# A change to a kernel

A Trainium2 kernel in Tile. Each change is traced through the code before it is run; then its result is given, and at the end why.

## The inputs

From the reference program:

~~~python
D_MODEL = 1024
BATCH = 1
SEQ = 512
DEPTH = 1
GRID_W = 64
CTX_LEN = 256
NA_HEADS = 8
NA_HEAD_DIM = 64
NA_WIDTH = NA_HEADS * NA_HEAD_DIM
NA_KH = 8
NA_KW = 16
NA_QB_W = 16
NA_KB_W = NA_QB_W + NA_KW
NA_NCB = GRID_W // NA_QB_W
HG_HEADS = 4
HG_DK = 128
HG_WIDTH = HG_HEADS * HG_DK
HG_CHUNK = 64
MIX_WIDTH = NA_WIDTH + HG_WIDTH
IN_COLS = 3 * NA_WIDTH + 5 * HG_WIDTH
PEER_HEADS = 8
PEER_NKEYS = 128
PEER_EXPERTS = PEER_NKEYS * PEER_NKEYS
PEER_TOPK = 16
PEER_DQ = 256
PEER_BLOCK = 128
N_MOD = 6
EPS = 1e-6
SB_HEADS = 8
SB_HEAD_DIM = 64
SB_WIDTH = SB_HEADS * SB_HEAD_DIM
MLA_HEADS = 8
MLA_NOPE_DIM = 64
MLA_ROPE_DIM = 32
MLA_V_DIM = 64
MLA_Q_RANK = 384
MLA_KV_RANK = 256
MLA_WIDTH = MLA_HEADS * MLA_V_DIM
MLA_QK_DIM = MLA_NOPE_DIM + MLA_ROPE_DIM
Q_BLOCK = 128
ROPE_BASE = 10000.0
SPLITS = (SB_WIDTH, SB_WIDTH, SB_WIDTH, SB_WIDTH,
          MLA_Q_RANK, MLA_KV_RANK, MLA_ROPE_DIM, MLA_WIDTH,
          D_MODEL, D_MODEL)
IN_WIDTH = int(sum(SPLITS))
def setup_inputs(seed=0):
    out = dict(first_inputs(seed))
    for name, value in second_inputs(seed + 1).items():
        if name != "x":
            out[name + "_2"] = value
    return out
def setup_inputs(seed=0):
    import zlib
    import numpy as np
    out = dict(_drawn_inputs(seed))
    spreads = {}
    factors = {'ctx': 2.833,
     'b_mod': 5.407,
     'norm1': 5.118,
     'norm2': 3.796,
     'na_rpb': 8.0,
     'hg_lb': 5.201,
     'hg_norm': 6.613,
     'b_ada_2': 8.0,
     'norm_gain_2': 8.0,
     'q_norm_gain_2': 8.0,
     'w_uq_2': 6.682,
     'kv_norm_gain_2': 8.0,
     'w_ukv_2': 3.224,
     'w_branch_b_2': 3.332,
     'final_norm_gain_2': 2.773}
    for name, (base, spread) in spreads.items():
        noise = np.random.default_rng([zlib.crc32(name.encode()), seed]).standard_normal(out[name].shape)
        drawn = base * np.exp(spread * noise) if base else spread * noise
        out[name] = jnp.asarray(drawn.astype(out[name].dtype))
    for name, factor in factors.items():
        out[name] = (out[name] * factor).astype(out[name].dtype)
    return out
~~~

## The kernel

This version passes the check below. Parts that the changes do not touch are left out, as marked.

~~~python
import math
from contextlib import ExitStack
import numpy as np
import concourse.bass as bass
import concourse.tile as tile
from concourse import mybir
from concourse.masks import make_identity
F32 = mybir.dt.float32
I32 = mybir.dt.int32
U32 = mybir.dt.uint32
AF = mybir.ActivationFunctionType
OP = mybir.AluOpType
AX = mybir.AxisListType
PSUM = bass.MemoryType.PSUM
P = 128
T = 512
L = 256
TC = T + L
D = 1024
KT = D // P
NB = T // P
EPS = 1e-6
NEG = -1e30
GW = 256
NA_W = ((0, 2), (0, 3), (1, 3), (2, 2))
def _cols(w, width=GW):
    k, n = w.shape
    return w.reshape(k // P, P, n // width, width).transpose(2, 1, 0, 3).reshape(n // width, P, (k // P) * width)
def _pcol(v):
    v = v.reshape(-1, v.shape[-1])
    return v.reshape(v.shape[0], -1, P).transpose(2, 0, 1).reshape(P, -1)
def _na_index():
    idx = []
# ... lines 34 to 38 left out
        r2 = np.arange(8)[None, :, None]
# ... lines 40 to 52 left out
def layout(i):
# ... lines 54 to 93 left out
    rope[64:, 0] = np.tile(inv, 4)
    rope[64:, 1] = np.tile(np.concatenate([-np.ones(16), np.ones(16)]), 2)
# ... lines 96 to 104 left out
    f["smask"] = np.concatenate([t >= s, t < s], axis=1).astype(np.float32)
    return {k: np.ascontiguousarray(v) for k, v in f.items()}
F32R = mybir.dt.float32r
DRAM = bass.MemoryType.DRAM
BF16 = mybir.dt.bfloat16
NDENSE = 3
NS = 6
NSP = 88
PRE = 52
GEN = 3
GR = 1
G0 = 4
G1 = G0 + GR * 4 * NDENSE
BORDER = (3, 0, 1, 2)
NLIST = 8
HOLD = (34, 44, 51)
LAST = 4
MOD_ORDER = (0, 5, 1, 6, 2, 7, 3, 4)
EARLY = 3
NAB = 3
def program(tc, a, out, tap=None):
    nc = tc.nc
    V, S, G, PE, DMA = nc.vector, nc.scalar, nc.gpsimd, nc.tensor, nc.sync
    top = ExitStack()
    def pool(es, name, bufs=1, space=None, side=None):
        kw = dict(name=name, bufs=bufs)
        if space is not None:
            kw["space"] = space
        if side is not None:
            kw["side"] = side
        if space is not DRAM:
            kw["reuse_waits"] = "tile"
        return es.enter_context(tc.tile_pool(**kw))
    def raw(t, off, dims):
        return bass.AP(tensor=t.tensor, offset=t.offset + off, ap=[t.ap[0]] + [list(d) for d in dims])
    def dbg(name, t):
        if tap is not None and name in tap:
            DMA.dma_start(tap[name], t)
# ... lines 143 to 145 left out
    ident = cp.tile([P, P], F32, name="ident")
    make_identity(nc, ident)
    ones = cp.tile([P, 2], F32, name="ones")
    V.memset(ones, 1.0)
    mhalf = cp.tile([P, 1], F32, name="mhalf")
    V.memset(mhalf, -0.5)
    vecs = cp.tile([P, 125], F32, name="vecs")
    n1T, ng2T, bmT, baT, qgT, kgT, lbT, n2T, nfT = (
        vecs[:, x:y] for x, y in ((0, 8), (8, 16), (16, 64), (64, 88), (88, 91), (91, 93), (93, 109), (109, 117), (117, 125)))
    cs = cp.tile([P, KT, 3], F32, name="cs")
# ... lines 156 to 158 left out
    def mm(ps, lhs, rhs, first=True, last=True):
        last_mm[0] = PE.matmul(ps, lhs, rhs, start=first, stop=last)
    class Split:
        def __init__(self, hi, lo):
            self.hi, self.lo = hi, lo
    class Chunks:
        def __init__(self, n):
            self.t = [None] * n
        def __getitem__(self, ix):
            return self.t[ix[1]][:, ix[2]]
    def split(src, hi, lo, ehi=None, elo=None):
        (ehi or S.copy)(hi, src)
        (elo or V.tensor_tensor)(lo, src, hi.bitcast(F32), op=OP.subtract)
    def wload(name, j, k=KT):
        his, los = [], []
        for k0 in range(0, k, 4):
            n = min(4, k - k0)
            r = wpool["w"].tile([P, 4, GW], F32, name="wr")[:, :n, :]
            DMA.dma_start(r.rearrange("p k n -> p (k n)"), a[name][j][:, k0 * GW:(k0 + n) * GW])
            hi = wpool["w"].tile([P, 4, GW], F32R, name="wh")[:, :n, :]
            lo = wpool["w"].tile([P, 4, GW], F32R, name="wl")[:, :n, :]
            split(r, hi, lo)
            his += [hi[:, i, :] for i in range(n)]
            los += [lo[:, i, :] for i in range(n)]
        return Split(his, los)
    def proj_T(ps, w, m0, m, x, n0, n, k=KT):
        ms, ns = slice(m0, m0 + m), slice(n0, n0 + n)
        for kt in range(k):
            mm(ps[:m, :n], w.hi[kt][:, ms], x.hi[:, kt, ns], kt == 0, False)
            mm(ps[:m, :n], w.hi[kt][:, ms], x.lo[:, kt, ns], False, False)
            mm(ps[:m, :n], w.lo[kt][:, ms], x.hi[:, kt, ns], False, kt == k - 1)
    def proj_N(ps, x, t0, w, n=GW, k=KT):
        ts = slice(t0, t0 + P)
        for kt in range(k):
            mm(ps[:, :n], x.hi[:, kt, ts], w.hi[kt][:, :n], kt == 0, False)
            mm(ps[:, :n], x.hi[:, kt, ts], w.lo[kt][:, :n], False, False)
            mm(ps[:, :n], x.lo[:, kt, ts], w.hi[kt][:, :n], False, kt == k - 1)
    def rsqrt_mean(dst, ss, n):
        w = ss.shape[-1]
        V.tensor_scalar(dst, ss, 1.0 / n, EPS, op0=OP.mult, op1=OP.add)
        G.tensor_tensor(dst, dst, mhalf.to_broadcast([P, w]), op=OP.pow)
    def rstd_of(src, scr):
        ss = sm.tile([P, 1], F32, name="ss")
        S.activation(scr, src, AF.Square, accum_out=ss)
        r = sm.tile([P, 1], F32, name="rstd")
        rsqrt_mean(r, ss, D)
        return r
    cvec = cp.tile([P, 3 * KT + 32], F32, name="cvec")
# ... lines 207 to 211 left out
    pick = cp.tile([P, 32], F32, name="pick")
    V.reduce_sum(pick, ident.rearrange("p (g c) -> p c g", g=4), axis=AX.X)
    modT = cp.tile([P, 9, KT], F32, name="modT")
    def gemv_rows(ps, w, k0):
        for i in range(4):
            mm(ps[32 * i:32 * i + 32, :], cvec[:, 3 * (k0 + i):3 * (k0 + i) + 32], w[:, i, :], k0 == 0, k0 == 4)
    def gemv_T(pl, ps_pool, wname, part, v, slot, bias, tag="pm", share=False):
        for h2 in range(2):
            ps = ps_pool.tile([P, 512], F32, name=tag)
            for h in range(2):
                hf = 2 * h2 + h
                for k0 in (0, 4):
                    w = wpool["w"].tile([P, 4, GW], F32, name="wr") if share else pl.tile([P, 4, GW], F32, name="wg", bufs=2)
                    DMA.dma_start(w.rearrange("p k n -> p (k n)"), a[wname][4 * part + hf][:, k0 * GW:(k0 + 4) * GW])
                    gemv_rows(ps[:, h * GW:(h + 1) * GW], w, k0)
            row = pl.tile([P, 512], F32, name="row", bufs=1)
            S.copy(row, ps)
            ps = ps_pool.tile([P, 512], F32, name=tag)[:, :KT].rearrange("p (k o) -> p k o", o=2)
# ... lines 230 to 232 left out
    def bcast(ps_pool, dst, colT):
        for hf in range(2):
            ps = ps_pool.tile([P, 512], F32, name="pm")
            for k in range(4):
                mm(ps[:, k * P:(k + 1) * P], colT[:, 4 * hf + k:4 * hf + k + 1].to_broadcast([P, P]), ident)
            S.copy(dst[:, hf * 512:(hf + 1) * 512], ps)
    def to_hT(srcs, x, off, A_, B_, tp, stg):
        n = len(srcs) * P
        for kt in range(KT):
            ps = tp.tile([P, 512], F32, name="tp")
            for j, s_ in enumerate(srcs):
                PE.transpose(ps[:, j * P:(j + 1) * P], s_[:, kt * P:(kt + 1) * P], ident)
            t = stg.tile([P, 512], F32, name="hf", bufs=2)
            S.activation(t[:, :n], ps[:, :n], AF.Identity, bias=B_[:, kt:kt + 1], scale=A_[:, kt:kt + 1])
            split(t[:, :n], x.hi[:, kt, off:off + n], x.lo[:, kt, off:off + n], V.tensor_copy, V.tensor_tensor)
    eY = ExitStack()
    yp = pool(eY, "yT", side="right")
    yT = yp.tile([P, KT, T], F32, name="yT")
    class Turns:
        def __init__(self, *pools):
            self.pools, self.n = pools, 0
        def tile(self, *args, **kw):
            self.n += 1
            return self.pools[self.n % len(self.pools)].tile(*args, **kw)
# ... lines 257 to 263 left out
    hT = Split(hp.tile([P, KT, TC], F32R, name="hTh"), hp.tile([P, KT, TC], F32R, name="hTl"))
    with ExitStack() as es:
        st = pool(es, "stage", 2)
        pg = pool(es, "pg", 1, PSUM)
        xs = []
        mrow = st.tile([P, 2 * D], F32, name="mrow", bufs=1)
        for i, j in enumerate(MOD_ORDER):
            if 1 <= i <= NB:
                t = st.tile([P, D], F32, name="xin", bufs=4)
                DMA.dma_start(t, a["x"][(i - 1) * P:i * P, :])
                xs.append(t)
            ps = pg.tile([P, 512], F32, name=f"pg{i % 2}")
            for k0 in (0, 4):
                w = st.tile([P, 4, GW], F32, name="wm", bufs=6)
# ... lines 278 to 280 left out
        for b in range(2):
            t = st.tile([P, D], F32, name="cin", bufs=2)
            DMA.dma_start(t, a["ctx"][b * P:(b + 1) * P, :])
            xs.append(t)
        pt = pg.tile([P, 2 * KT, 2], F32, name="pt")
        for j in range(2 * KT):
            mm(pt[:, j, :], mrow[:, j * P:(j + 1) * P], pick[:, 0:2])
        mx = [cp.tile([P, 2 * KT], F32, name=f"mx{v}") for v in range(2)]
# ... lines 289 to 291 left out
        for t in xs:
            scr = st.tile([P, D], F32, name="scr", bufs=2)
# ... lines 294 to 297 left out
    cosT = cp.tile([P, T], F32, name="cosT")
    with ExitStack() as eh:
        st = pool(eh, "ropes", 1)
        po32 = st.tile([P, T], I32, name="po32")
        DMA.dma_start(po32[64:P], a["pos"].to_broadcast([64, T]))
        rp = st.tile([P, 2], F32, name="rp")
        DMA.dma_start(rp, a["rope"])
        ang = st.tile([P, T], F32, name="ang")
# ... lines 306 to 309 left out
        PIB = 3.1415925
        for lo_, hi_, sh in ((96, P, 0.0), (64, 96, 0.25)):
            nf = st.tile([P, T], F32, name="nf")[lo_:hi_]
            ni = st.tile([P, T], I32, name="ni")[lo_:hi_]
# ... lines 314 to 329 left out
    kT = kvp.tile([P, 4, TC], F32, name="kT")
    vp = kvp.tile([P, 6, 512], F32, name="vp")
    lb0 = cp.tile([P, 8], F32, name="lb0")
    lb1 = cp.tile([P, 8], F32, name="lb1")
    z0, z1 = lbT[:, 0:8], lbT[:, 8:16]
    lm = sm.tile([P, 8], F32, name="lbm")
# ... lines 336 to 344 left out
    with ExitStack() as es:
        gp = pool(es, "gla")
        g2 = pool(es, "gla2", 2)
        lev = gp.tile([P, 7, P], I32, name="lev")
# ... lines 349 to 351 left out
        for p in range(2):
            Fs = [g2.tile([P, 2, TC], F32, name="F") for _ in range(2)]
            for d in range(2):
                w = wload("w_in", 8 + 2 * d + p)
                for h in range(2):
                    F_ = Fs[h]
                    for n0, n in ((0, T), (T, L)):
                        ps = pm.tile([P, 512], F32, name="pm")
# ... lines 360 to 365 left out
            for h in range(2):
                ps = pm.tile([P, 512], F32, name="pm")
                proj_T(ps, w, h * P, P, hT, 0, T)
                Qr = g2.tile([P, T], F32, name="Qr")
# ... lines 370 to 372 left out
            vn = gp.tile([P, 6, GW], F32, name="vn")
            w = wload("w_in", 12 + p)
            for t in range(6):
                ps = pm.tile([P, 512], F32, name="pm")
                proj_N(ps, hT, t * P, w)
                S.copy(vn[:, t, :], ps[:, :GW])
            hgnB = gp.tile([P, GW], F32, name="hgnB")
            DMA.dma_start(hgnB, a["hgn"][:, p * GW:(p + 1) * GW].to_broadcast([P, GW]))
            gs = gp.tile([P, NB, GW], F32, name="gs")
            w = wload("w_in", 14 + p)
            for t in range(NB):
                ps = pm.tile([P, 512], F32, name="pm")
# ... lines 385 to 388 left out
            for h in range(2):
                F_, Qr = Fs[h], Qrs[h]
                vh = vn[:, :, h * P:(h + 1) * P]
                K_ = g2.tile([P, 2, TC], F32, name="K")
                Q_ = g2.tile([P, 2, T], F32, name="Q")
# ... lines 394 to 396 left out
                A_ = g2.tile([P, NB, P], F32, name="A")
                K0 = g2.tile([P, T], F32, name="Kx")
                V.tensor_add(K0, K_[:, 0, :T], K_[:, 1, :T])
                ps = pA.tile([P, NB, P], F32, name="pA")
# ... lines 401 to 405 left out
                for k in range(7):
                    h_ = 1 << k
                    b2 = 2 * h_
                    Kx = g2.tile([P, T], F32, name="Kx")
# ... lines 410 to 413 left out
                    ps = pA.tile([P, NB, P], F32, name="pA")
# ... lines 415 to 423 left out
                    tn = gp.tile([P, 2, nt // 2], F32, name=f"tot{k}")
# ... lines 425 to 429 left out
                St = gp.tile([P, 2, NB, P], F32, name="St")
                for d in range(2):
                    chunks = [4, 5] + ([0, 1, 2] if d == 0 else [3, 2, 1])
                    kn = g2.tile([P, 5, P], F32, name="kn")
                    ps = pA.tile([P, NB, P], F32, name="pA")
                    ps2 = pA.tile([P, NB, P], F32, name="pA")
# ... lines 436 to 439 left out
                    ps = pA.tile([P, NB, P], F32, name="pA")
# ... lines 441 to 449 left out
                ss = sm.tile([P, NB], F32, name="hss")
                rs = sm.tile([P, NB], F32, name="hrs")
                scr = gp.tile([P, P], F32, name="hscr")
                po = pO.tile([P, NB, P], F32, name="pO")
# ... lines 454 to 461 left out
                yn = gp.tile([P, NB, P], F32, name="yn")
                for c in range(NB):
                    V.scalar_tensor_tensor(yn[:, c, :], po[:, c, :], rs[:, c:c + 1], gs[:, c, h * P:(h + 1) * P], op0=OP.mult, op1=OP.mult)
                ps = tp.tile([P, 512], F32, name="tp")
# ... lines 466 to 468 left out
    def vproj(j):
        w = wload("w_in", 4 + j)
        cs_ = slice(j * GW, (j + 1) * GW)
        for t in range(6):
            ps = pm.tile([P, 512], F32, name="pm")
# ... lines 474 to 477 left out
            vt = kvp.tile([P, GW], F32, name="vt", bufs=2)
# ... lines 479 to 483 left out
    def kproj(j):
        w = wload("w_in", 2 + j)
        for m in range(2):
            ps = pm.tile([P, 512], F32, name="pm")
            proj_T(ps, w, m * P, P, hT, 0, T)
            S.copy(kT[:, 2 * j + m, :T].rearrange("p (b r c) -> p b r c", r=8, c=16), ps.rearrange("p (r b c) -> p b r c", b=4, c=16))
            ps = pm.tile([P, 512], F32, name="pm")
            proj_T(ps, w, m * P, P, hT, T, L)
            S.copy(kT[:, 2 * j + m, T:], ps[:, :L])
# ... lines 493 to 496 left out
    with ExitStack() as es:
# ... lines 498 to 500 left out
        qT = np_.tile([P, 4, T], F32, name="qT")
        def qproj(j):
            w = wload("w_in", j)
            for m in range(2):
                ps = pm.tile([P, 512], F32, name="pm")
                proj_T(ps, w, m * P, P, hT, 0, T)
                S.mul(qT[:, 2 * j + m, :].rearrange("p (b r c) -> p b r c", r=8, c=16), ps.rearrange("p (r b c) -> p b r c", b=4, c=16), 0.125)
# ... lines 508 to 513 left out
        HH = [slice(0, 64), slice(64, P)]
        for hp2 in range(4):
            pv = pV.tile([P, 4, P], F32, name="pv")
            sums = n2.tile([P, 8], F32, name="sums")
            bts = []
            for hh in range(2):
                bt = n2.tile([P, 2304], F32, name="nab", bufs=NAB)
                DMA.dma_start(bt, a["nab"][2 * hp2 + hh])
                bts.append(bt)
            for qb in (0, 1, 3, 2):
# ... lines 524 to 527 left out
                pss = [pS.tile([P, 1024], F32, name="pS") for _ in range(2)]
# ... lines 529 to 532 left out
                for hh in range(2):
                    sc = n2.tile([P, 640], F32, name="sc", bufs=4)
                    mx_ = sm.tile([P, 1], F32, name="mx")
# ... lines 536 to 538 left out
                    pT = n2.tile([P, 5, P], F32, name="pT", bufs=4)
                    gw = 4 if nk == 2 else 3
                    for g0 in range(0, nk + 2, gw):
                        m = min(gw, nk + 2 - g0)
                        pt = tp.tile([P, 512], F32, name="tp")
# ... lines 544 to 554 left out
            rs_ = pm.tile([P, 512], F32, name="pm")
# ... lines 556 to 558 left out
            rn = n2.tile([P, T], F32, name="rn")
# ... lines 560 to 564 left out
            if hp2 < 3:
                part = 2 + hp2
                gemv_T(gv, pm, "w_mod", part, 0, part, bmT[:, part * 8:part * 8 + 8])
        V.scalar_tensor_tensor(modT[:, 4, :], modT[:, 4, :], 1.0, n2T, op0=OP.add, op1=OP.mult)
    dbg("yT", yT)
    eH.close()
    ND = NDENSE
    nd = ND * P
    dpx = pool(top, "dramx", 1, DRAM)
    x1d = dpx.tile([NB, P, D], F32, name="x1d")
# ... lines 575 to 577 left out
    h2T = Split(hq.tile([P, KT, T], F32R, name="h2h"), hq.tile([P, KT, T], F32R, name="h2l"))
    eM = ExitStack()
    dp = pool(eM, "dram", 1, DRAM)
    gd = dp.tile([32, P, ND * 4, P], F32, name="gd")
    sd = dp.tile([NSP, P, ND * P], F32, name="sd")
    mp = pool(eM, "mid")
    gt2T = modT[:, 5, :]
    h2g = {b: mp.tile([P, D], F32, name=f"h2_{b}") for b in range(ND, NB)}
    idx = {b: mp.tile([P, P], I32, name=f"idx{b}") for b in range(ND, NB)}
    gate = {b: mp.tile([P, P], F32, name=f"gate{b}") for b in range(ND, NB)}
    selT = [mp.tile([P, 3, P], F32, name=f"selT{b}") for b in range(ND)]
    ior = mp.tile([P, P], F32, name="ior")
    def h2_of(b, x):
        t = h2g[b] if b in h2g else st.tile([P, D], F32, name="h2t")
        r = rstd_of(x, t)
        V.scalar_tensor_tensor(t, x, r, A2, op0=OP.mult, op1=OP.mult)
        V.tensor_add(t, t, B2)
        c0 = b * P
        for g in range(2):
            ps = tp.tile([P, 512], F32, name="tp").rearrange("p (k c) -> p k c", k=4)
            for k in range(4):
                kt = 4 * g + k
                PE.transpose(ps[:, k, :], t[:, kt * P:(kt + 1) * P], ident)
            hi, lo = (x_[:, 4 * g:4 * g + 4, c0:c0 + P] for x_ in (h2T.hi, h2T.lo))
            S.copy(hi, ps)
            V.tensor_tensor(lo, ps, hi.bitcast(F32), op=OP.subtract)
    sbuf = pool(eM, "sbufS", NS)
    pS = pool(eM, "pS3", 2, PSUM)
    with ExitStack() as es:
        st = pool(es, "stage2", 2)
        tp = pool(es, "tp2a", 2, PSUM)
        pm = pool(es, "pm2a", 3, PSUM)
        A2 = st.tile([P, D], F32, name="A2", bufs=1)
        B2 = st.tile([P, D], F32, name="B2", bufs=1)
        yS = Split(st.tile([P, KT, T], F32R, name="yh", bufs=1), st.tile([P, KT, T], F32R, name="yl", bufs=1))
        gt1 = st.tile([P, D], F32, name="gt1", bufs=1)
        bcast(pm, gt1, modT[:, 2, :])
        xt = [st.tile([P, D], F32, name=f"x{b}", bufs=1) for b in range(NB)]
# ... lines 616 to 619 left out
        for j in range(4):
# ... lines 621 to 625 left out
            for b in range(NB):
                ps = pm.tile([P, 512], F32, name="pm")
                proj_N(ps, yS, b * P, w)
                t = st.tile([P, GW], F32, name="t1")
# ... lines 630 to 636 left out
    def s_part(e, elo=None):
        u_ = wpool["w"].tile([P, KT, P], F32, name="wr")
        DMA.dma_start(u_.rearrange("p a b -> p (a b)"), a["uT"][e])
        hi = wpool["w"].tile([P, KT, P], F32R, name="wh")
        lo = wpool["w"].tile([P, KT, P], F32R, name="wl")
        split(u_, hi, lo, S.copy, elo)
        ps = pS.tile([P, 512], F32, name="pS3")
        for kt in range(KT):
            mm(ps[:, :nd], hi[:, kt, :], h2T.hi[:, kt, :nd], kt == 0, False)
            mm(ps[:, :nd], hi[:, kt, :], h2T.lo[:, kt, :nd], False, False)
            mm(ps[:, :nd], lo[:, kt, :], h2T.hi[:, kt, :nd], False, kt == KT - 1)
        r = sbuf.tile([P, nd], F32, name="S")
        S.activation(r, ps[:, :nd], AF.Gelu)
        return r
    for e in range(EARLY):
        DMA.dma_start(sd[e], s_part(e, V.tensor_tensor))
    ug = pool(eM, "uvg", 1)
    nfB = ug.tile([P, D], F32, name="nfB")
    DMA.dma_start(nfB, a["rows"][0:1, :].to_broadcast([P, D]))
    S.activation(nfB, nfB, AF.Square)
    gt2 = ug.tile([P, D], F32, name="gt2")
    acc = {b: ug.tile([P, D], F32, name=f"pacc{b}") for b in range(ND, NB)}
    eU = ExitStack()
    up = pool(eU, "uv", 4)
    ux = pool(eU, "uvx", 1)
    dts = {b: ux.tile([P, P], F32, name=f"dts{b}") for b in range(ND, NB)}
    for b in acc:
        V.memset(acc[b], 0.0)
    GRP = 2
    def gather(b, j0):
        tl = []
        for j in range(j0, j0 + GRP):
            uv = up.tile([P, 2 * D], F32, name="uv")
            G.indirect_dma_start(out=uv, out_offset=None, in_=a["uv"], in_offset=bass.IndirectOffsetOnAxis(ap=idx[b][:, j:j + 1], axis=0))
            V.scalar_tensor_tensor(uv[:, :D], uv[:, :D], 1.0, h2g[b], op0=OP.mult, op1=OP.mult, accum_out=dts[b][:, j:j + 1])
            tl.append(uv)
        ds_ = dts[b][:, j0:j0 + GRP]
        S.activation(ds_, ds_, AF.Gelu)
        V.tensor_mul(ds_, ds_, gate[b][:, j0:j0 + GRP])
        for j in range(j0, j0 + GRP):
            V.scalar_tensor_tensor(acc[b], tl[j - j0][:, D:], dts[b][:, j:j + 1], acc[b], op0=OP.mult, op1=OP.add)
    todo = [(b, j0) for b in range(ND, NB) for j0 in range(0, P, GRP)]
    prog = [0]
    def run_gather(upto):
        for k in range(prog[0], min(upto, len(todo))):
            gather(*todo[k])
        prog[0] = max(prog[0], upto)
    eR = ExitStack()
    tp = pool(eR, "tp2", 1, PSUM)
    pm = pool(eR, "pm2", 4, PSUM)
    rb = pool(eR, "routeb")
    r2 = rb
    keysT = rb.tile([P, 16, P], F32, name="keysT")
    DMA.dma_start(keysT.rearrange("p a b -> p (a b)"), a["keysT"])
    ior32 = rb.tile([P, P], I32, name="ior32")
    G.iota(ior32, pattern=[[1, P]], base=0, channel_multiplier=0)
    V.tensor_copy(ior, ior32)
    iob = rb.tile([P, 16, 16], BF16, name="iob")
    V.tensor_copy(iob, ior[:, :16, None].to_broadcast([P, 16, 16]))
    zer = rb.tile([P, P], F32, name="zer")
    V.memset(zer, 0.0)
    def top16(src, w, val, pos):
        t = r2.tile([P, P], F32, name="mr", bufs=1)[:, :w]
        V.max(val[:, 0:8], src)
        V.max_index(pos[:, 0:8], val[:, 0:8], src)
        V.match_replace(t, val[:, 0:8], src, -3e38)
        V.max(val[:, 8:16], t)
        V.max_index(pos[:, 8:16], val[:, 8:16], t)
    REG = ((0, 1, 16, 0), (1, 3, 8, 16), (4, 4, 4, 40), (8, 8, 1, 56))
    svs = [rb.tile([P, 16, 16], F32, name=f"sv{b}") for b in range(NB)]
    sis = [rb.tile([P, 16, 16], U32, name=f"si{b}") for b in range(NB)]
    def routing(b):
        sv, si = svs[b], sis[b]
        sif = r2.tile([P, 8, 2, 16], BF16, name="sif")
        V.tensor_copy(sif.rearrange("p a b c -> p (a b) c"), si)
        cand = r2.tile([P, 8, 64], F32, name="cand")
# ... lines 713 to 717 left out
        tv = r2.tile([P, 8, 16], F32, name="tv")
        ti = r2.tile([P, 8, 16], U32, name="ti")
# ... lines 720 to 723 left out
        for lim in (16, 40, 56):
            m_ = rb.tile([P, P], U32, name=f"msk{lim}")
            V.tensor_scalar(m_, tp_, lim, None, op0=OP.is_ge)
            ms.append(m_)
        ab = r2.tile([P, 2, P], F32, name="ab")
        V.memset(ab[:, 0], 0.0)
        V.tensor_copy(ab[:, 1], tp_)
        for i, (sh, sub, msk) in enumerate(((3, 1.0, 7), (2, 6.0, 3))):
            u = rb.tile([P, P], U32, name="du")
            f_ = rb.tile([P, P], F32, name="df")
# ... lines 734 to 736 left out
            u = rb.tile([P, P], U32, name="du")
            f_ = rb.tile([P, P], F32, name="df")
# ... lines 739 to 741 left out
        f_ = rb.tile([P, P], F32, name="df")
# ... lines 743 to 745 left out
        abb = r2.tile([P, 2, 8, 16], BF16, name="abb")
        V.tensor_copy(abb.rearrange("p s h k -> p s (h k)"), ab)
        sel = []
        for s_ in range(2):
            eq = r2.tile([P, 8, 16, 16], BF16, name="eq", bufs=1)
            V.tensor_tensor(eq, abb[:, s_][:, :, None, :].to_broadcast([P, 8, 16, 16]), iob[:, None].to_broadcast([P, 8, 16, 16]), op=OP.is_equal)
            V.tensor_tensor(eq, eq, sif[:, :, s_, :][:, :, :, None].to_broadcast([P, 8, 16, 16]), op=OP.mult)
            for w in (8, 4, 2):
                V.tensor_tensor(eq[:, :, 0:w, :], eq[:, :, 0:w, :], eq[:, :, w:2 * w, :], op=OP.add)
            t = r2.tile([P, 8, 16], F32, name=f"sel{s_}")
            V.tensor_tensor(t, eq[:, :, 0, :], eq[:, :, 1, :], op=OP.add)
            sel.append(t.rearrange("p a b -> p (a b)"))
        tm = r2.tile([P, 8, 16], F32, name="tm")
        V.tensor_tensor(tm, tv, tv[:, :, 0:1].to_broadcast([P, 8, 16]), op=OP.subtract)
        S.activation(tm, tm, AF.Exp)
        ts_ = r2.tile([P, 8], F32, name="ts")
        V.reduce_sum(ts_, tm, axis=AX.X)
        V.reciprocal(ts_, ts_)
        gt_ = gate[b] if b in gate else r2.tile([P, P], F32, name="gt_")
        V.tensor_tensor(gt_.rearrange("p (h k) -> p h k", k=16), tm, ts_[:, :, None].to_broadcast([P, 8, 16]), op=OP.mult)
        if b in idx:
            V.scalar_tensor_tensor(sel[0], sel[0], 128.0, sel[1], op0=OP.mult, op1=OP.add)
            V.tensor_copy(idx[b], sel[0])
        else:
            ps = tp.tile([P, 512], F32, name="tp").rearrange("p (k c) -> p k c", k=4)
            with tc.issue_after(after[HOLD[b]].ins):
                for j, t in enumerate((sel[0], sel[1], gt_)):
                    PE.transpose(ps[:, j, :], t, ident)
            S.copy(selT[b], ps[:, :3, :])
    for j in range(8):
        qT = r2.tile([P, 2, T], F32, name="pqT", bufs=2)
        w = wload("wq", j)
        for m in range(2):
            ps = pm.tile([P, 512], F32, name="pm")
# ... lines 780 to 782 left out
        for i in BORDER:
            ps = pm.tile([P, 512], F32, name="pm")
            for m in range(2):
                mm(ps[:, m * P:(m + 1) * P], qT[:, m, i * P:(i + 1) * P], keysT[:, 2 * j + m, :])
            sc = r2.tile([P, 2, P], F32, name="rsc", bufs=NLIST)
# ... lines 788 to 799 left out
    after = {}
    for e in range(EARLY, PRE):
        DMA.dma_start(sd[e], s_part(e))
        after[e] = last_mm[0]
    for b in BORDER:
        routing(b)
    run_gather(G0)
    eR.close()
    with ExitStack() as es:
# ... lines 809 to 811 left out
        for b in range(ND):
            i1_, i2_, g_ = (selT[b][:, k, :] for k in range(3))
            for tg in range(4):
                for e in range(PRE + GEN * (4 * b + tg), PRE + GEN * (4 * b + tg + 1)):
                    DMA.dma_start(sd[e], s_part(e))
                stg = gg.tile([P, P, 32], F32, name="stg")
                for t8 in range(0, 32, 8):
                    ts = slice(tg * 32 + t8, tg * 32 + t8 + 8)
                    bc = lambda z: z[:, ts][:, :, None].to_broadcast([P, 8, P])
                    iob8 = ior[:, None, :].to_broadcast([P, 8, P])
                    Rh = oh.tile([P, 8, P], F32, name="Rh")
                    ri = V.tensor_tensor(Rh, iob8, bc(i1_), op=OP.is_equal)
                    Lq = oh.tile([P, 8, P], F32, name="Lq")
# ... lines 825 to 831 left out
                    for t4 in range(0, 8, 4):
                        ps = pG.tile([P, 4, P], F32, name="pG")
# ... lines 834 to 852 left out
    with ExitStack() as es:
        d2 = pool(eU, "dense2", 2)
        tail = []
        def v_part(bl, z):
            n, Wh, Wl, vh, vl = z
            for b in bl:
                bs = slice(b * P, (b + 1) * P)
                for hf in range(2):
                    hs = slice(hf * 512, (hf + 1) * 512)
                    mm(po[b, hf], Wh[:, bs], vh[:, hs], n == 0, False)
                    mm(po[b, hf], Wh[:, bs], vl[:, hs], False, False)
                    mm(po[b, hf], Wl[:, bs], vh[:, hs], False, n == P - 1)
        pO = pool(es, "pO3", 1, PSUM)
        po = {(b, hf): pO.tile([P, 512], F32, name=f"po{b}_{hf}") for b in range(ND) for hf in range(2)}
        Gt = None
        for n, e in enumerate(order):
            if e >= NSP and fresh:
                Ss[fresh[0]] = s_part(fresh[0], V.tensor_tensor)
                fresh.pop(0)
            if e < NSP:
                Ss[e] = d2.tile([P, nd], F32, name="Sr")
                DMA.dma_start(Ss[e], sd[e])
            if e % 4 == 0:
                Gt = d2.tile([P, ND * 4, 4, 32], F32, name="Gt")
                DMA.dma_start(Gt.rearrange("p a b c -> p (a b c)"), gd[e // 4].rearrange("p a b -> p (a b)"))
            v_ = wpool["w"].tile([P, D], F32, name="wr")
            DMA.dma_start(v_, a["uv"][e * P:(e + 1) * P, D:])
            vh = wpool["w"].tile([P, D], F32R, name="wh")
            vl = wpool["w"].tile([P, D], F32R, name="wl")
            split(v_, vh, vl)
            W = d2.tile([P, nd], F32, name="W")
            Sv = Ss.pop(e)
            wi = V.tensor_mul(W.rearrange("p (a c) -> p a c", c=32), Sv.rearrange("p (a c) -> p a c", c=32), Gt[:, :, e % 4, :])
            Wh = d2.tile([P, nd], F32R, name="Wh", bufs=LAST)
            Wl = d2.tile([P, nd], F32R, name="Wl", bufs=LAST)
            split(W, Wh, Wl, S.copy, V.tensor_tensor)
            tail.append((n, Wh, Wl, vh, vl))
            if n < P - LAST:
                v_part(range(ND), tail.pop())
            with tc.issue_after(wi.ins):
                run_gather(G1 + (len(todo) - G1) * (n + 1) // (P - 10))
            if n == 40:
                for hf in range(2):
                    ps = pS.tile([P, 512], F32, name="pS3")
                    for k in range(4):
                        mm(ps[:, k * P:(k + 1) * P], gt2T[:, 4 * hf + k:4 * hf + k + 1].to_broadcast([P, P]), ident)
                    S.copy(gt2[:, hf * 512:(hf + 1) * 512], ps)
        for b in range(ND):
            for z in tail:
# ... lines 902 to 905 left out
        xt = [xp.tile([P, D], F32, name=f"x{b}") for b in range(NB)]
        rr = xp.tile([P, NB, 2], F32, name="rr")
        for b in list(range(ND, NB)) + list(range(ND)):
            DMA.dma_start(xt[b], x1d[b])
            t = uf.tile([P, D], F32, name="fin", bufs=2)
            if b < ND:
                for hf in range(2):
                    sl = slice(hf * 512, (hf + 1) * 512)
                    V.tensor_mul(t[:, sl], po[b, hf], gt2[:, sl])
            else:
                V.tensor_mul(t, acc[b], gt2)
            V.tensor_add(xt[b], xt[b], t)
            ss = uf.tile([P, 2], F32, name="ss2", bufs=2)
            sq = uf.tile([P, D], F32, name="xsq", bufs=1)
# ... lines 920 to 925 left out
            t = uf.tile([P, D], F32, name="xs3", bufs=2)
            V.tensor_scalar_mul(t, xt[b], rr[:, b, 1:2])
            for g in range(2):
                ps = pS.tile([P, 512], F32, name="pS3").rearrange("p (k c) -> p k c", k=4)
                hf = uf.tile([P, 4, P], F32, name="hf", bufs=2)
# ... lines 931 to 937 left out
    with ExitStack() as es:
        bp = pool(es, "b2")
        hT = h2T
        smask = bp.tile([P, 2, P], F32, name="smask")
        DMA.dma_start(smask.rearrange("p a b -> p (a b)"), a["smask"])
        cmask = bp.tile([P, T], F32, name="cmask")
        DMA.dma_start(cmask, a["cmask"])
        oa = Split(bp.tile([P, 4, T], F32R, name="oah"), Chunks(4))
        obp = pool(es, "ob", side="right")
        ob = Split(obp.tile([P, 4, T], F32R, name="obh"), Chunks(4))
        eL = ExitStack()
        lp = pool(eL, "lat", side="right")
        cq = Split(lp.tile([P, 3, T], F32R, name="cqh"), Chunks(3))
        ck = Split(lp.tile([P, 2, T], F32R, name="ckh"), Chunks(2))
        kpe = lp.tile([P, T], F32, name="kpe")
# ... lines 953 to 956 left out
        def silu_proj(pool_, wname, j0):
            res = []
            for j in range(2):
                w = wload(wname, j0 + j)
                for m in range(2):
                    ps = pm.tile([P, 512], F32, name="pm")
                    proj_T(ps, w, m * P, P, hT, 0, T)
                    z = pool_.tile([P, T], F32, name="z", bufs=5)
                    S.activation(z, ps, AF.Sigmoid)
                    V.tensor_mul(z, z, ps)
                    res.append(z)
            return res
        def gate_out(pv, z, pool_, o, c):
            V.tensor_mul(z, pv.rearrange("p a b -> p (a b)"), z)
            o.lo.t[c] = pool_.tile([P, T], F32R, name="z", bufs=5)
            split(z, o.hi[:, c, :], o.lo.t[c], S.copy, V.tensor_tensor)
        def finish(pool_, prs, qb, pv, vt, hp2):
            pTs = []
            nkt = qb + 1
            for hh in range(2):
                pT = pool_.tile([P, 4, P], F32, name="pT", bufs=2)
                pt = tp.tile([P, 512], F32, name="tp")
# ... lines 979 to 987 left out
        def rope_into(dst, ps):
            t = lp.tile([P, T], F32, name="ropet")
            V.tensor_mul(dst[64:96], ps[64:96], cosT[64:96])
            V.tensor_mul(t[64:96], ps[96:P], cosT[96:P])
            V.tensor_add(dst[64:96], dst[64:96], t[64:96])
        with ExitStack() as eB:
            sp = pool(eB, "sb")
            qT = sp.tile([P, 4, T], F32, name="bqT")
            kT = sp.tile([P, 4, T], F32, name="bkT")
            vn = sp.tile([P, 4, 512], F32, name="bvn")
            zero = sp.tile([P, 1], F32, name="zero")
            V.memset(zero, 0.0)
            for j in range(2):
                w = wload("w_sb", 4 + j)
                for t in list(range(ND, NB)) + list(range(ND)):
                    ps = pm.tile([P, 512], F32, name="pm")
                    proj_N(ps, hT, t * P, w)
                    S.copy(vn[:, t, j * GW:(j + 1) * GW], ps[:, :GW])
            for j in (0, 2, 1, 3):
                w = wload("w_sb", j)
                for m in range(2):
                    ps = pm.tile([P, 512], F32, name="pm")
# ... lines 1010 to 1016 left out
            for hp2 in range(4):
                pv = pV.tile([P, 4, P], F32, name="pv")
                for qb in range(NB):
                    n = (qb + 1) * P
                    pss = [pS.tile([P, 512], F32, name="pS") for _ in range(2)]
# ... lines 1022 to 1024 left out
                    for ps in pss:
                        be = bb.tile([P, T], F32, name="be")
                        om = bb.tile([P, T + 8], F32, name="om")
# ... lines 1028 to 1038 left out
        for j in reversed(range(3)):
            w = wload("w_lat", j)
            for m in range(2):
                ps = pm.tile([P, 512], F32, name="pm")
                proj_T(ps, w, m * P, P, hT, 0, T)
                if 2 * j + m < 5:
                    t = lp.tile([P, T], F32, name="cr", bufs=6)
# ... lines 1046 to 1049 left out
        for c0, n, gain, dst in ((3, 2, kgT, ck), (0, 3, qgT, cq)):
            ps = pS.tile([P, 512], F32, name="pS")
            for c in range(n):
                sq = lp.tile([P, T], F32, name="ropet")
# ... lines 1054 to 1056 left out
            ssq = lp.tile([P, 8], F32, name="ssq")
# ... lines 1058 to 1060 left out
            rc = lp.tile([P, 8], F32, name="rc")
            rsqrt_mean(rc, ssq, n * P)
            rb_ = pS.tile([P, 512], F32, name="pS")
            for b in range(NB):
                mm(rb_[:, b * P:(b + 1) * P], rc[:, 2 * b:2 * b + 1].to_broadcast([P, P]), ident)
            for c in range(n):
                t = cr[c0 + c]
                V.scalar_tensor_tensor(t, t, gain[:, c:c + 1], rb_, op0=OP.mult, op1=OP.mult)
                dst.lo.t[c] = lp.tile([P, T], F32R, name="cr", bufs=6)
                split(t, dst.hi[:, c, :], dst.lo.t[c], S.copy, V.tensor_tensor)
        zb = silu_proj(obp, "w_gate", 0)
        with ExitStack() as en:
            nf2 = pool(en, "nf").tile([P, D], F32, name="nf2")
# ... lines 1074 to 1078 left out
        qm = ml.tile([P, 8, T], F32, name="qm")
        km = ml.tile([P, 8, T], F32, name="km")
        vm = ml.tile([P, 4, 512], F32, name="vm")
        for j in range(2):
            w = wload("w_uk", j, 2)
            for m in range(2):
                h = 4 * j + 2 * m
                ps = pm.tile([P, 512], F32, name="pm")
# ... lines 1087 to 1090 left out
        for j in range(4):
            w = wload("w_uq", j, 3)
            for m in range(2):
                h = 2 * j + m
                ps = pm.tile([P, 512], F32, name="pm")
# ... lines 1096 to 1098 left out
        for j in range(2):
            w = wload("w_uv", j, 2)
            for t in range(NB):
                ps = pm.tile([P, 512], F32, name="pm")
# ... lines 1103 to 1106 left out
        ga = gap_.tile([P, KT, T], F32, name="ga")
        with ExitStack() as em:
            mb = pool(em, "mlab", 3)
            SC = 1.0 / math.sqrt(96)
            for hp2 in range(4):
                pv = pV.tile([P, 4, P], F32, name="pv")
                for qb in range(NB):
                    n = (qb + 1) * P
                    prs = []
                    for hh in range(2):
                        h = 2 * hp2 + hh
                        ps = pS.tile([P, 512], F32, name="pS")
                        mm(ps[:, :n], qm[0:96, h, qb * P:(qb + 1) * P], km[0:96, h, :n])
                        pr = mb.tile([P, T], F32, name="pr")
                        mx_ = sm.tile([P, 1], F32, name="mx")
                        V.tensor_tensor_reduce(out=pr[:, :n], in0=ps[:, :n], in1=cmask[:, T - n:], scale=1.0, scalar=NEG, op0=OP.add, op1=OP.max, accum_out=mx_)
                        V.tensor_scalar_mul(mx_, mx_, -SC)
                        sum_ = sm.tile([P, 1], F32, name="sum")
# ... lines 1125 to 1131 left out
        for j in range(4):
            w = wload("w_gate", 2 + j)
            for m in range(2):
                ps = pm.tile([P, 512], F32, name="pm")
                proj_T(ps, w, m * P, P, hT, 0, T)
                S.copy(ga[:, 2 * j + m, :], ps)
        with ExitStack() as ef:
            fp = pool(ef, "fin", 2)
            gateB = fp.tile([P, D], F32, name="gateB", bufs=1)
            bcast(pm, gateB, modT[:, 8, :])
            mg = Split(fp.tile([P, KT, T], F32R, name="mgh", bufs=1), fp.tile([P, KT, T], F32R, name="mgl", bufs=1))
            for j in range(4):
                wg = wload("w_gate", 6 + j)
                gb = []
                for m in range(2):
                    c = 2 * j + m
                    ps = pm.tile([P, 512], F32, name="pm")
                    proj_T(ps, wg, m * P, P, hT, 0, T)
                    g = fp.tile([P, T], F32, name="gb")
# ... lines 1151 to 1153 left out
                for wn, o, gs in (("w_a", oa, [ga[:, 2 * j, :], ga[:, 2 * j + 1, :]]), ("w_b", ob, gb)):
                    wy = wload(wn, j, 4)
                    for m in range(2):
                        ps = pm.tile([P, 512], F32, name="pm")
# ... lines 1158 to 1163 left out
            fnB = fp.tile([P, D], F32, name="fnB", bufs=1)
            DMA.dma_start(fnB, a["rows"][1:2, :].to_broadcast([P, D]))
            def o2(b, j, w):
                ps = pm.tile([P, 512], F32, name="pm")
                proj_N(ps, mg, b * P, w)
                t = fp.tile([P, GW], F32, name="t1")
                sl = slice(j * GW, (j + 1) * GW)
                V.tensor_mul(t, ps[:, :GW], gateB[:, sl])
                V.tensor_add(xt[b][:, sl], xt[b][:, sl], t)
# ... lines 1173 to 1177 left out
            for b in range(NB):
                o2(b, 3, w)
                scr = fp.tile([P, D], F32, name="fscr", bufs=1)
# ... lines 1181 to 1185 left out
def kernel(**inputs):
# ... lines 1187 to 1191 left out
    for name, arr in host.items():
        arrays[f"in_{name}_dram"] = arr
        args[name] = nc.dram_tensor(f"in_{name}_dram", arr.shape, mybir.dt.from_np(arr.dtype), kind="ExternalInput").ap()
    out = nc.dram_tensor("out_0_dram", (T, D), F32, kind="ExternalOutput").ap()
# ... lines 1196 to 1200 left out
~~~

## The check

Each version is built for the chip and then run in the instruction-level simulator with its race detector on. The run must end, and the outputs must be finite and agree with the reference within bounds. A version can fail by a data race, a semaphore race, a deadlock, NaN or inf, wrong values, a read of memory that it has not written, or a refusal by the build. The simulator fills memory that was never written with NaN and refuses most reads of bytes that still belong to an earlier tile. Tile gives a tile its slot at its first write; tiles of one tag take their slots in the order in which the code first writes them, while other ready work may be reordered; a deadlock over slots is found when the kernel is built.

## Change 1, to the kernel above

~~~diff
--- before.py
+++ after.py
@@ -109,15 +109,16 @@
 BF16 = mybir.dt.bfloat16
 NDENSE = 3
 NS = 6
-NSP = 88
-PRE = 52
+NSP = 84
+PRE = 51
 GEN = 3
 GR = 1
 G0 = 4
-G1 = G0 + GR * 4 * NDENSE
+G1 = G0 + 11
 BORDER = (3, 0, 1, 2)
 NLIST = 8
-HOLD = (34, 44, 51)
+XG = 32
+HOLD = (34, 44, 50)
 LAST = 4
 MOD_ORDER = (0, 5, 1, 6, 2, 7, 3, 4)
 EARLY = 3
@@ -569,7 +570,9 @@
     dbg("yT", yT)
     eH.close()
     ND = NDENSE
-    nd = ND * P
+    nd = ND * P - XG
+    NTG = nd // 32
+    XS = P // XG
     dpx = pool(top, "dramx", 1, DRAM)
     x1d = dpx.tile([NB, P, D], F32, name="x1d")
     eWB = ExitStack()
@@ -578,20 +581,27 @@
     h2T = Split(hq.tile([P, KT, T], F32R, name="h2h"), hq.tile([P, KT, T], F32R, name="h2l"))
     eM = ExitStack()
     dp = pool(eM, "dram", 1, DRAM)
-    gd = dp.tile([32, P, ND * 4, P], F32, name="gd")
-    sd = dp.tile([NSP, P, ND * P], F32, name="sd")
+    gd = dp.tile([32, P, NTG, P], F32, name="gd")
+    sd = dp.tile([NSP, P, nd], F32, name="sd")
     mp = pool(eM, "mid")
     gt2T = modT[:, 5, :]
-    h2g = {b: mp.tile([P, D], F32, name=f"h2_{b}") for b in range(ND, NB)}
-    idx = {b: mp.tile([P, P], I32, name=f"idx{b}") for b in range(ND, NB)}
-    gate = {b: mp.tile([P, P], F32, name=f"gate{b}") for b in range(ND, NB)}
+    XB = ND - 1
+    r0 = P - XG
+    ncol = {b: P for b in range(ND, NB)}
+    ncol[XB] = XG
+    h2g = {b: mp.tile([P, D], F32, name=f"h2_{b}") for b in ncol}
+    idx = {b: mp.tile([P, n], I32, name=f"idx{b}") for b, n in ncol.items()}
+    gate = {b: mp.tile([P, n], F32, name=f"gate{b}") for b, n in ncol.items()}
     selT = [mp.tile([P, 3, P], F32, name=f"selT{b}") for b in range(ND)]
     ior = mp.tile([P, P], F32, name="ior")
     def h2_of(b, x):
-        t = h2g[b] if b in h2g else st.tile([P, D], F32, name="h2t")
+        t = h2g[b] if b >= ND else st.tile([P, D], F32, name="h2t")
         r = rstd_of(x, t)
         V.scalar_tensor_tensor(t, x, r, A2, op0=OP.mult, op1=OP.mult)
         V.tensor_add(t, t, B2)
+        if b == XB:
+            for g in range(XS):
+                DMA.dma_start(h2g[b][g * XG:(g + 1) * XG, :], t[r0:P, :])
         c0 = b * P
         for g in range(2):
             ps = tp.tile([P, 512], F32, name="tp").rearrange("p (k c) -> p k c", k=4)
@@ -659,7 +669,8 @@
     eU = ExitStack()
     up = pool(eU, "uv", 4)
     ux = pool(eU, "uvx", 1)
-    dts = {b: ux.tile([P, P], F32, name=f"dts{b}") for b in range(ND, NB)}
+    acc[XB] = ux.tile([P, D], F32, name="paccx")
+    dts = {b: ux.tile([P, n], F32, name=f"dts{b}") for b, n in ncol.items()}
     for b in acc:
         V.memset(acc[b], 0.0)
     GRP = 2
@@ -675,7 +686,7 @@
         V.tensor_mul(ds_, ds_, gate[b][:, j0:j0 + GRP])
         for j in range(j0, j0 + GRP):
             V.scalar_tensor_tensor(acc[b], tl[j - j0][:, D:], dts[b][:, j:j + 1], acc[b], op0=OP.mult, op1=OP.add)
-    todo = [(b, j0) for b in range(ND, NB) for j0 in range(0, P, GRP)]
+    todo = [(b, j0) for b, n in ncol.items() for j0 in range(0, n, GRP)]
     prog = [0]
     def run_gather(upto):
         for k in range(prog[0], min(upto, len(todo))):
@@ -761,9 +772,17 @@
         ts_ = r2.tile([P, 8], F32, name="ts")
         V.reduce_sum(ts_, tm, axis=AX.X)
         V.reciprocal(ts_, ts_)
-        gt_ = gate[b] if b in gate else r2.tile([P, P], F32, name="gt_")
+        gt_ = gate[b] if b >= ND else r2.tile([P, P], F32, name="gt_")
         V.tensor_tensor(gt_.rearrange("p (h k) -> p h k", k=16), tm, ts_[:, :, None].to_broadcast([P, 8, 16]), op=OP.mult)
-        if b in idx:
+        if b == XB:
+            xf = r2.tile([P, P], F32, name="xf")
+            xi = r2.tile([P, P], I32, name="xi")
+            V.scalar_tensor_tensor(xf[r0:P], sel[0][r0:P], 128.0, sel[1][r0:P], op0=OP.mult, op1=OP.add)
+            V.tensor_copy(xi[r0:P], xf[r0:P])
+            for g in range(XS):
+                DMA.dma_start(idx[b][g * XG:(g + 1) * XG, :], xi[r0:P, g * XG:(g + 1) * XG])
+                DMA.dma_start(gate[b][g * XG:(g + 1) * XG, :], gt_[r0:P, g * XG:(g + 1) * XG])
+        if b >= ND:
             V.scalar_tensor_tensor(sel[0], sel[0], 128.0, sel[1], op0=OP.mult, op1=OP.add)
             V.tensor_copy(idx[b], sel[0])
         else:
@@ -811,7 +830,7 @@
         pG = pool(es, "pG", 4, PSUM)
         for b in range(ND):
             i1_, i2_, g_ = (selT[b][:, k, :] for k in range(3))
-            for tg in range(4):
+            for tg in range(min(4, NTG - 4 * b)):
                 for e in range(PRE + GEN * (4 * b + tg), PRE + GEN * (4 * b + tg + 1)):
                     DMA.dma_start(sd[e], s_part(e))
                 stg = gg.tile([P, P, 32], F32, name="stg")
@@ -873,18 +892,19 @@
                 Ss[e] = d2.tile([P, nd], F32, name="Sr")
                 DMA.dma_start(Ss[e], sd[e])
             if e % 4 == 0:
-                Gt = d2.tile([P, ND * 4, 4, 32], F32, name="Gt")
+                Gt = d2.tile([P, NTG, 4, 32], F32, name="Gt")
                 DMA.dma_start(Gt.rearrange("p a b c -> p (a b c)"), gd[e // 4].rearrange("p a b -> p (a b)"))
             v_ = wpool["w"].tile([P, D], F32, name="wr")
             DMA.dma_start(v_, a["uv"][e * P:(e + 1) * P, D:])
             vh = wpool["w"].tile([P, D], F32R, name="wh")
             vl = wpool["w"].tile([P, D], F32R, name="wl")
             split(v_, vh, vl)
-            W = d2.tile([P, nd], F32, name="W")
+            W = d2.tile([P, ND * P], F32, name="W")
+            G.memset(W[:, nd:], 0.0)
             Sv = Ss.pop(e)
-            wi = V.tensor_mul(W.rearrange("p (a c) -> p a c", c=32), Sv.rearrange("p (a c) -> p a c", c=32), Gt[:, :, e % 4, :])
-            Wh = d2.tile([P, nd], F32R, name="Wh", bufs=LAST)
-            Wl = d2.tile([P, nd], F32R, name="Wl", bufs=LAST)
+            wi = V.tensor_mul(W[:, :nd].rearrange("p (a c) -> p a c", c=32), Sv.rearrange("p (a c) -> p a c", c=32), Gt[:, :, e % 4, :])
+            Wh = d2.tile([P, ND * P], F32R, name="Wh", bufs=LAST)
+            Wl = d2.tile([P, ND * P], F32R, name="Wl", bufs=LAST)
             split(W, Wh, Wl, S.copy, V.tensor_tensor)
             tail.append((n, Wh, Wl, vh, vl))
             if n < P - LAST:
@@ -898,6 +918,9 @@
                         mm(ps[:, k * P:(k + 1) * P], gt2T[:, 4 * hf + k:4 * hf + k + 1].to_broadcast([P, P]), ident)
                     S.copy(gt2[:, hf * 512:(hf + 1) * 512], ps)
         for b in range(ND):
+            if b == XB:
+                for hf in range(2):
+                    mm(po[b, hf][r0:P, :], pick[:, :XG], acc[b][:, hf * 512:(hf + 1) * 512], False, False)
             for z in tail:
                 v_part((b,), z)
         eU.close()
~~~

### Trace

1. Inventory of the diff, in order.
 - Constants: NSP 88→84, PRE 52→51, G1 becomes G0 + 11, XG = 32 is new, HOLD ends in 50.
 - `nd` becomes 3·128−32 = 352, NTG = 11, XS = 4.
 - DRAM tiles `gd` and `sd` shrink to 11 groups and 352 columns. New `h2g[2]` [128,1024], `idx[2]` and `gate[2]` [128,32].
 - `h2_of` gains four DMAs for block 2.
 - `acc[2]` and `dts[2]` go in pool `ux`; `todo` is rebuilt from `ncol`.
 - `routing` gains tags `xf` and `xi`, and eight DMAs.
 - The group loop is cut to `min(4, NTG - 4 * b)`.
 - The dense loop has Gt with 11 groups, W, Wh and Wl at 384 columns, and a Pool memset of W's last 32 columns.
 - The tail gains two `pick` matmuls into `po[2, hf][96:128]`.

2. Do the expert ranges still meet? EARLY covers 0..2 and the pre loop 3..50. The group loop takes `range(PRE + GEN * (4 * b + tg), ...)`. Its first trip is 51..53. A middle trip, b=1 tg=2, is group 6 and gives 69..71. For b=2 the limit is min(4, 3) = 3, so the last group is 10, giving 81..83. So sd[0..83] are all written exactly once, and NSP = 84. The dense loop reads sd only `if e < NSP`. HOLD for b=2 asks `after[50]`, the last key of `range(EARLY, PRE)`. The ranges meet. The build of `order`, `fresh` and `Ss` is left out; 84 is still a multiple of 4, as `e % 4 == 0` with Gt wants.

3. Shapes at nd = 352. `ps[:, :nd]` is 1408 bytes of a 2048-byte bank. `r` is [P,352], sd[e] is [P,352], and `Sr` is [P,352]. Gt is 11·4·32 = 1408 columns, and gd[e//4] flattens to 11·128 = 1408. `Sv.rearrange(c=32)` gives a = 11, matching Gt[:, :, e % 4, :] and W[:, :352]. These agree. The store into gd is left out; group numbers 0..10 are the only ones the loop makes.

4. Is h2g[2] filled before its reads? `t` is normalised for block 2, then `DMA.dma_start(h2g[b][g * XG:(g + 1) * XG, :], t[r0:P, :])` runs for g=0..3, covering partitions 0–31, 32–63, 64–95 and 96–127 with tokens 96..127 of block 2. The condition changed to `b >= ND`, so `t` is the `h2t` tile and not h2g[2] itself, which would have been a DMA onto itself. The next writer of that `h2t` slot waits for the DMA reads, since Tile tracks tile accesses. All 128 rows are written.

5. `routing(2)`. Does the `if b == XB` block skip or spoil the transpose branch? The next test is `if b >= ND`, false for 2, so the else branch still transposes sel[0], sel[1] and gt_. The new index goes into `xf`, not sel[0], so the selectors stay intact. `V.scalar_tensor_tensor(xf[r0:P], sel[0][r0:P], ...)` has both SBUF inputs starting at partition 96, one quadrant, which keeps clear of the two-quadrant hazard that the Trainium skill describes for VectorE. Only xf[96:128] and xi[96:128] are written, and only those rows are read. For b=3, `gate[3]` and idx[3] are [P,128], as before.

6. Index mapping. Partition 32g+i, column c of idx[2] gets xi[96+i, 32g+c], and gate[2] the same column of gt_. h2g[2] row 32g+i is token 96+i. So 4·32 = 128 selections of each token are spread over four partition groups, each exactly once. The DMA sources have equal shapes of [32,32] and F32→F32 or I32→I32, so no cast is asked of the SP queue. The mapping is sound.

7. Gathers. `ncol` is {3:128, 2:32} in insertion order, so `todo` has 64 + 16 = 80 entries, block 3 first. G0 = 4 touches only block 3. G1 = 15 agrees with eleven groups at one gather each. In the dense loop, n=0 asks for 15 + 65·1//118 = 15, n=60 for 15 + 65·61//118 = 48, and n=117 for 15 + 65 = 80. Thus every entry is issued before the tail. For block 2, j runs to 31, inside idx, gate and dts of width 32. dts columns are written through `accum_out` before the Gelu reads them. acc[2] is zeroed, because `for b in acc` runs after `acc[XB] = ux.tile(...)`.

8. Can the new `G.memset(W[:, nd:], 0.0)` lock? It is W's first write, so it takes the slot (two of them). It sits on the Pool queue with the indirect DMAs. At n=2 it needs W of n=0 released, by S.copy and the subtract of trip 0. The Pool DMAs before it wait for uv slots (four), freed by VectorE gather work of earlier or the same trip; with `issue_after(wi.ins)` that work follows `wi` of its own trip. `wi` of trip n needs the W slot, Sv and Gt. The subtract of trip n+1 needs memset n+1, which, if it is queued behind the gathers of trip n, needs them issued, and they need VectorE work of trip n or before. Every arrow points back in program order, so no cycle closes. The scheduler emits Pool and VectorE work that is ready, which keeps that direction.

9. Does W reach the split fully written? Columns 0..351 by `wi`, 352..383 by the memset. They are disjoint, and the split reads both after waits that Tile makes from tile accesses. No NaN is left in Wh or Wl, and v_part for block 2 uses Wh[:, 256:384], the last 32 columns zero. So po[2][96:128] receives exact zeros from the dense part.

10. The `pick` matmuls. pick[p, c] = sum over g of ident[p, 32g + c], which is 1 where p mod 32 = c. The product with acc[2] gives row c = sum over g of acc[2][32g + c], the full sum for token 352 + c, put in po[2, hf][96:128]. lhs is [128,32], rhs [128,512] F32, output start partition 96, a legal column tile; the output fills one bank. Flags: start=False. Were the bits cleared later by a start? `n == 0` starts happened in the first trip over all four quadrants; after that every matmul adds. By the PSUM page of the Trainium skill, a matmul without first_mm accumulates where the bit is set, and trip 0 set all 512 columns in quadrant 3. The stop comes with n == 127 in `tail`, later. Mixing an fp32 pass with float32r passes in one group changes only operand precision; PSUM holds fp32. A builder objection to it is not shown.

11. Lifetime. acc[2] lives in `ux`, under eU; the matmuls are written before `eU.close()`, and later use takes `po` for b < ND and acc[3] from `ug`. `pick` is in `cp`, which stays. Nothing reads freed bytes.

12. Space. Growth: mid 4096+128+128, ux 4096+128, rb 512+512, about 9.4 KiB; savings 6·128 in `S`, and 2·128 + 2·512 in d2. Several pools and the width of `wpool` are left out, so the total cannot be formed; this remains an open risk.

13. Weighing. No race, unwritten read or miscount was found. The riskiest access is the accumulate of `pick` into po[2][96:128]; it is closed by the trip-0 `n == 0` start and `G.memset(W[:, nd:], 0.0)`. The remaining danger is SBUF space, which would be a refusal by the build. The forecast is a pass.

Verdict before the run: it passes the check (chance of passing: 80 in 100).

### Result

The version passed the check.

## Why change 1 passed

A near version produced NaN or inf:

~~~text
NonfiniteError: sd_4190 has 45056 nan elements, 100%
~~~

From that version to this one:

~~~diff
--- before.py
+++ after.py
@@ -110,6 +110,6 @@
 NDENSE = 3
 NS = 6
-NSP = 88
-PRE = 52
+NSP = 84
+PRE = 51
 GEN = 3
 GR = 1
@@ -119,5 +119,5 @@
 NLIST = 8
 XG = 32
-HOLD = (34, 44, 51)
+HOLD = (34, 44, 50)
 LAST = 4
 MOD_ORDER = (0, 5, 1, 6, 2, 7, 3, 4)
~~~

The easiest place to break was the bookkeeping of `sd`. A slab `sd[e]` is read in the dense loop for every `e < NSP`. It is written only by `range(EARLY)`, by `range(EARLY, PRE)` and by the group loop, at GEN = 3 experts per group. So the code needs PRE + GEN·NTG = NSP.

The old kernel had 52 + 3·12 = 88. Cutting `nd` to 352 makes NTG = 11, and the loop `range(min(4, NTG - 4 * b))` then makes 4 + 4 + 3 groups. The lines that keep it right are `NSP = 84` and `PRE = 51`: 51 + 33 = 84, the last group writing 81..83.

The near version kept `NSP = 88` and `PRE = 52`. Its writes end at 52 + 33 = 85, so sd[85], sd[86] and sd[87] have no writer, while `DMA.dma_start(Ss[e], sd[e])` still takes them. Memory never written is filled with NaN. The message fits: 45056 = 128·352, one whole slab, 100% NaN. Which of the three was read first is not printed, because the build of `order` is left out.

The rule comes from the code's own counts; the message confirms it. What a chip would hold in those slabs was not run.

The trace in hindsight. Step 2 decided it: it ran the group loop at groups 0, 6 and 10, reached 81..83, and set that against `e < NSP`. Recounted, 0..2, 3..50 and 51..83 cover 84 slabs once each. It closed the very place where the near version fails, though step 13 named the `pick` accumulate as the riskiest access instead.



Step 7 leaned on left-out lines for "eleven groups at one gather each", and steps 7 and 10 on `order` giving 128 trips. The result settles step 12's open doubt about SBUF space, and the build's acceptance of fp32 and float32r matmuls in one group in step 10.

To carry over. When a change cuts the number of groups in a loop that also produces spilled slabs, recount the writers (here PRE + GEN times the groups) against the bound that the reader uses (here NSP).
